# A change to a kernel

A Trainium2 kernel in Tile. Each change is traced through the code before it is run; then its result is given, and at the end why.

## The inputs

From the reference program:

~~~python
D_MODEL = 2048
BATCH = 1
SEQ = 512
DEPTH = 1
CHUNK = 64
Q_BLOCK = 128
SSM_WIDTH = 1024
SSM_GROUP = 16
SSM_GROUPS = SSM_WIDTH // SSM_GROUP
SSM_STATE = 64
ATTN_WIDTH = 1024
N_HEADS = 8
HEAD_DIM = ATTN_WIDTH // N_HEADS // 2
V_DIM = 2 * HEAD_DIM
IN_WIDTH = SSM_WIDTH + 3 * ATTN_WIDTH + 2 * D_MODEL
_FF_RAW = -(-8 * D_MODEL // 3)
D_FF = -(-_FF_RAW // 256) * 256
N_BUCKETS = 32
MAX_DISTANCE = 128
RMS_EPS = 1e-6
SUBLN_EPS = 1e-5
kernel_name = "hybrid_s5_diffattn_gated_block"
~~~

The reference program's inputs, by name, type and shape:

~~~text
x: float32 [1, 512, 2048]
norm1_w: float32 [1, 2048]
w_in: float32 [1, 2048, 8192]
lam_re: float32 [1, 64, 64]
lam_im: float32 [1, 64, 64]
log_step: float32 [1, 64]
ssm_b_re: float32 [1, 64, 64, 16]
ssm_b_im: float32 [1, 64, 64, 16]
ssm_c_re: float32 [1, 64, 16, 64]
ssm_c_im: float32 [1, 64, 16, 64]
ssm_d: float32 [1, 1024]
w_glu: float32 [1, 1024, 1024]
b_glu: float32 [1, 1024]
q_norm_w: float32 [1, 64]
k_norm_w: float32 [1, 64]
lambda_q1: float32 [1, 64]
lambda_k1: float32 [1, 64]
lambda_q2: float32 [1, 64]
lambda_k2: float32 [1, 64]
subln_w: float32 [1, 128]
w_proj_ssm: float32 [1, 1024, 2048]
w_proj_attn: float32 [1, 1024, 2048]
w_out: float32 [1, 2048, 2048]
rel_bias: float32 [32, 8]
norm2_w: float32 [1, 2048]
w_ffn_gate: float32 [1, 2048, 5632]
w_ffn_up: float32 [1, 2048, 5632]
w_ffn_down: float32 [1, 5632, 2048]
~~~

## The kernel

This version passes the check below. Parts that the changes do not touch are left out, as marked.

~~~python
import math
from contextlib import ExitStack, contextmanager
import concourse.bass as bass
import concourse.tile as tile
from concourse import mybir
from concourse.masks import make_identity
F32 = mybir.dt.float32
F32R = mybir.dt.float32r
I32 = mybir.dt.int32
AF = mybir.ActivationFunctionType
ALU = mybir.AluOpType
AX = mybir.AxisListType
PSUM = bass.MemoryType.PSUM
DRAM = bass.MemoryType.DRAM
P = 128
T = 512
D = 2048
NT = T // P
KD = D // P
SW = 1024
AW = 1024
DFF = 5632
NH = 8
NREL = 639
LAMBDA_INIT = 0.8 - 0.6 * math.exp(-0.3 * 0)
CK = 2
class Block:
    def __init__(self, ctx, tc, a):
        self.ctx, self.tc, self.nc, self.a = ctx, tc, tc.nc, a
        self.bands = [0, 10_000_000, 20_000_000]
        tc.cur_priority = self.bands[1]
        pool = lambda name, bufs, **kw: ctx.enter_context(tc.tile_pool(name=name, bufs=bufs, **kw))
        self.cst = pool("cst", 1)
        self.wp = pool("wp", 2)
        self.sl = pool("sl", 1)
        self.wk = pool("wk", 7)
        self.ps = pool("ps", 3, space=PSUM)
        self.dr = pool("dr", 1, space=DRAM)
        self.n = 0
    @contextmanager
    def band(self, i):
        old = self.tc.cur_priority
        self.tc.cur_priority = self.bands[i]
        yield
        self.bands[i] = self.tc.cur_priority
        self.tc.cur_priority = old
    def uid(self, s):
        self.n += 1
        return f"{s}_{self.n}"
    def work(self, shape=(P, T), dt=F32):
        return self.wk.tile(list(shape), dt, tag="wk", name=self.uid("wk"))
    def aux(self):
        return self.ps.tile([P, T], F32, tag="aux", bufs=3, name=self.uid("aux"))
    def slab(self, tag, shape, dt):
        return self.sl.tile(list(shape), dt, tag=tag, name=self.uid(tag))
    def constants(self):
        nc, a = self.nc, self.a
        self.ident = self.cst.tile([P, P], F32, name="ident")
        make_identity(nc, self.ident)
        self.mask = self.cst.tile([P, 4, 2, 16], F32, name="mask")
        nc.vector.memset(self.mask, 0.0)
        nc.vector.memset(self.mask[0:64, :, 0, :], 1.0)
        nc.vector.memset(self.mask[64:128, :, 1, :], 1.0)
        self.nmask = self.cst.tile([P, 4, 2, 16], F32, name="nmask")
        nc.vector.tensor_scalar(self.nmask, self.mask, -1.0, None, op0=ALU.mult)
        self.d_skip = self.cst.tile([P, SW // P], F32, name="d_skip")
        nc.sync.dma_start(self.d_skip, a["ssm_d"][0].rearrange("(t p) -> p t", p=P))
    def rsqrt(self, pool, v, n):
        nc = self.nc
        f = pool.tile([P, n], F32, tag=f"rs_f{n}", name=self.uid("rs"))
        yi = pool.tile([P, n], I32, tag=f"rs_i{n}", name=self.uid("rs"))
        t = pool.tile([P, n], F32, tag=f"rs_t{n}", name=self.uid("rs"))
        nc.vector.tensor_copy(f, v.bitcast(I32))
        nc.vector.tensor_scalar(yi, f, -0.5, 1597463007.0, op0=ALU.mult, op1=ALU.add)
        y = yi.bitcast(F32)
        for _ in range(3):
            nc.vector.tensor_tensor(t, y, y, op=ALU.mult)
            nc.vector.tensor_tensor(t, t, v, op=ALU.mult)
            nc.vector.tensor_scalar(t, t, -0.5, 1.5, op0=ALU.mult, op1=ALU.add)
            nc.vector.tensor_tensor(y, y, t, op=ALU.mult)
        return y
    def exp(self, pool, x, n):
        nc = self.nc
        new = lambda dt=F32: pool.tile([P, n], dt, name=self.uid("ex"))
# ... lines 85 to 111 left out
    def sincos(self, pool, th, n):
        nc = self.nc
        new = lambda: pool.tile([P, n], F32, name=self.uid("sc"))
        ts = nc.vector.tensor_scalar
        tt = nc.vector.tensor_tensor
        k, kh, r, q, z, sp, cp = new(), new(), new(), new(), new(), new(), new()
# ... lines 118 to 131 left out
        tt(sp, sp, z, op=ALU.mult)
        ts(sp, sp, -1.6666654611e-1, None, op0=ALU.add)
        tt(sp, sp, z, op=ALU.mult)
        tt(sp, sp, r, op=ALU.mult)
        tt(sp, sp, r, op=ALU.add)
# ... lines 137 to 143 left out
        f, f2, odd, even, sg = new(), new(), new(), new(), new()
# ... lines 145 to 151 left out
        tt(s, sp, even, op=ALU.mult)
# ... lines 153 to 155 left out
        tt(q, sp, odd, op=ALU.mult)
        tt(c, c, q, op=ALU.add)
        two = new()
        ts(two, f2, 4.0, None, op0=ALU.is_equal)
# ... lines 160 to 165 left out
    def s5_params(self):
        nc, a, tc = self.nc, self.a, self.tc
        NJ = 32
        keep = lambda name, shape=(P, NJ): self.cst.tile(list(shape), F32, name=name)
        ts, tt = nc.vector.tensor_scalar, nc.vector.tensor_tensor
        with tc.tile_pool(name="s5p", bufs=1) as pool:
            new = lambda: pool.tile([P, NJ], F32, name=self.uid("sp"))
            nat = pool.tile([NJ, 3, P], F32, name="s5nat")
            ls = pool.tile([NJ, 2], F32, name="s5ls")
            nc.sync.dma_start(nat[:, 0, :], a["lam_re"][0].rearrange("(j g) p -> j (g p)", g=2))
            nc.sync.dma_start(nat[:, 1, :], a["lam_im"][0].rearrange("(j g) p -> j (g p)", g=2))
            nc.sync.dma_start(ls, a["log_step"][0].rearrange("(j g) -> j g", g=2))
            nc.vector.tensor_copy(
                nat[:, 2, :].rearrange("j (g p) -> j g p", g=2), ls.unsqueeze(2).broadcast_to([NJ, 2, 64]))
            tp = self.aux()
            for i in range(3):
                nc.tensor.transpose(tp[:, i * NJ:(i + 1) * NJ], nat[:, i, :], self.ident[:NJ, :NJ])
            lr, li, lst = new(), new(), new()
            ts(lr, tp[:, 0:NJ], -1e-4, None, op0=ALU.min)
            nc.vector.tensor_copy(li, tp[:, NJ:2 * NJ])
            nc.vector.tensor_copy(lst, tp[:, 2 * NJ:3 * NJ])
# ... lines 187 to 215 left out
            tmp = pool.tile([P, NJ, 8], F32, name="s5tmp")
# ... lines 217 to 253 left out
    def s5_pools(self, stack):
        e = lambda name, bufs: stack.enter_context(self.tc.tile_pool(name=name, bufs=bufs))
        self.s5a = e("s5a", 1)
        self.s5w = e("s5w", 8)
        self.s5s = e("s5s", 8)
    def s5_weights(self, t):
# ... lines 260 to 262 left out
        br = pool.tile([P, 4, 16], F32, tag="br", name=self.uid("br"))
        bi = pool.tile([P, 4, 16], F32, tag="bi", name=self.uid("bi"))
        for dst, src in ((br, a["ssm_b_re"]), (bi, a["ssm_b_im"])):
# ... lines 266 to 268 left out
        bb = pool.tile([P, 2, 4, 16], F32, tag="bb", name=self.uid("bb"))
        q = pool.tile([P, 4, 16], F32, tag="bq", name=self.uid("bq"))
# ... lines 271 to 276 left out
        bh = pool.tile([P, 2, 4, 16], F32R, tag="bh", name=self.uid("bh"))
        bl = pool.tile([P, 2, 4, 16], F32, tag="bl", name=self.uid("bl"))
        nc.vector.tensor_copy(bh, bb)
        tt(bl, bb, bh.bitcast(F32), op=ALU.subtract)
        blk = pool.tile([P, 4, 2, 4, 32], F32, tag="blk", name=self.uid("blk"))
        for ri in range(2):
            for r in range(4):
                src = bh.bitcast(F32) if r % 2 == 0 else bl
                tt(blk[:, :, ri, r, :].rearrange("p q (g c) -> p q g c", g=2),
                   src[:, ri].unsqueeze(2).broadcast_to([P, 4, 2, 16]), self.mask, op=ALU.mult)
        BT = pool.tile([P, 4, 2, P], F32R, tag="BT", bufs=2, name=self.uid("BT"))
        for h in range(2):
            tp = self.aux()
            for q in range(2):
                for ri in range(2):
                    nc.tensor.transpose(tp[:, (2 * q + ri) * P:(2 * q + ri + 1) * P],
                                        blk[:, 2 * h + q, ri].rearrange("p r c -> p (r c)"), self.ident)
            nc.scalar.activation(BT[:, 2 * h:2 * h + 2].rearrange("p q r s -> p (q r s)"), tp, AF.Copy)
        cn = pool.tile([P, 2, 2, 64], F32, tag="cn", name=self.uid("cn"))
        for ri, src in enumerate((a["ssm_c_re"], a["ssm_c_im"])):
            for d in range(2):
                nc.gpsimd.dma_start(cn[:, ri, d, :], src[0, 8 * t:8 * t + 8].rearrange("g c p -> (g c) p"))
        CT = pool.tile([P, 2, P], F32, tag="CT", bufs=2, name=self.uid("CT"))
        tp = self.aux()
        for ri in range(2):
            nc.tensor.transpose(tp[:, ri * P:(ri + 1) * P], cn[:, ri].rearrange("p d s -> p (d s)"), self.ident)
            tt(CT[:, ri].rearrange("p (q g c) -> p q g c", q=4, g=2),
               tp[:, ri * P:(ri + 1) * P].rearrange("p (q g c) -> p q g c", q=4, g=2),
               self.mask if ri == 0 else self.nmask, op=ALU.mult)
        return BT, CT
    def s5_table(self, j):
        nc = self.nc
        c = self.s5w.tile([P, T], F32, tag="s5w", name=self.uid("c"))
        s = self.s5w.tile([P, T], F32, tag="s5w", name=self.uid("s"))
        nc.scalar.activation(c[:, 0:16], self.c16[:, j, :], AF.Copy)
        nc.scalar.activation(s[:, 0:16], self.s16[:, j, :], AF.Copy)
        for n, pc, ps, nps in self.pw:
            lo, hi = slice(0, n), slice(n, 2 * n)
            nc.scalar.activation(c[:, hi], c[:, lo], AF.Copy, scale=pc[:, j:j + 1])
            nc.scalar.activation(s[:, hi], s[:, lo], AF.Copy, scale=pc[:, j:j + 1])
            nc.vector.scalar_tensor_tensor(c[:, hi], s[:, lo], nps[:, j:j + 1], c[:, hi], op0=ALU.mult, op1=ALU.add)
            nc.vector.scalar_tensor_tensor(s[:, hi], c[:, lo], ps[:, j:j + 1], s[:, hi], op0=ALU.mult, op1=ALU.add)
        return c, s
    def s5_tile(self, t, u):
        nc = self.nc
        tt = nc.vector.tensor_tensor
        BT, CT = self.s5_weights(t)
        uh = self.s5w.tile([P, T], F32R, tag="s5w", name=self.uid("uh"))
        ul = self.s5w.tile([P, T], F32R, tag="s5w", name=self.uid("ul"))
        nc.scalar.activation(uh, u, AF.Copy)
        tt(ul, u, uh.bitcast(F32), op=ALU.subtract)
        ust = self.s5a.tile([P, 4, T], F32R, tag="ust", name=self.uid("ust"))
        for q in range(4):
            for r in range(4):
                nc.gpsimd.dma_start(ust[32 * r:32 * r + 32, q, :], (uh if r < 2 else ul)[32 * q:32 * q + 32, :])
        new = lambda: self.s5w.tile([P, T], F32, tag="s5w", name=self.uid("t"))
        states = []
        for q in range(4):
            j = 4 * t + q
            c, s = self.s5_table(j)
            bu = []
            for ri in range(2):
                b = self.aux()
                nc.tensor.matmul(b, BT[:, q, ri, :], ust[:, q, :], start=True, stop=True)
                bu.append(b)
            mag = self.mag[:, j:j + 1].broadcast_to([P, T])
            t1, t2 = new(), new()
            tt(t1, c, bu[0], op=ALU.mult)
# ... lines 345 to 352 left out
            sr = self.s5s.tile([P, T], F32, tag="s5s", name=self.uid("sr"))
            si = self.s5s.tile([P, T], F32, tag="s5s", name=self.uid("si"))
# ... lines 355 to 358 left out
            tt(t4, c, t3, op=ALU.mult)
            tt(si, si, t4, op=ALU.add)
            states.append((sr, si))
        y = self.aux()
        for ri in range(2):
            for q in range(4):
                nc.tensor.matmul(y[32 * q:32 * q + 32, :], CT[:, ri, 32 * q:32 * q + 32], states[q][ri],
                                 start=(ri == 0), stop=(ri == 1))
        nc.vector.scalar_tensor_tensor(u, u, self.d_skip[:, t:t + 1], y, op0=ALU.mult, op1=ALU.add)
    def wchunk(self, w, k0, c0):
        nc = self.nc
        with self.band(0):
            raw = self.wp.tile([P, CK, T], F32, tag="raw", bufs=3, name=self.uid("raw"))
            nc.sync.dma_start(raw, w[k0 * P:(k0 + CK) * P, c0:c0 + T].rearrange("(k p) c -> p k c", p=P))
            hi = self.wp.tile([P, CK, T], F32R, tag="whi", name=self.uid("whi"))
            lo = self.wp.tile([P, CK, T], F32R, tag="wlo", name=self.uid("wlo"))
            nc.scalar.activation(hi, raw, AF.Copy)
            nc.vector.tensor_tensor(lo, raw, hi.bitcast(F32), op=ALU.subtract)
        return hi, lo
    def linear(self, form, w, nk, c0, x, evac, k0=0):
        nc = self.nc
        acc = [self.ps.tile([P, T], F32, tag="lin", bufs=5, name=self.uid("lin")) for _ in range(4)]
        for kc in range(nk // CK):
            hi, lo = self.wchunk(w, k0 + kc * CK, c0)
            with self.band(2):
                for kk in range(CK):
                    k = kc * CK + kk
                    xh, xl = x(k)
                    for b in range(4):
                        bs = slice(b * P, (b + 1) * P)
                        if form == "A":
                            pairs = ((xh[:, bs], hi[:, kk, :]), (xh[:, bs], lo[:, kk, :]), (xl[:, bs], hi[:, kk, :]))
                        else:
                            pairs = ((hi[:, kk, bs], xh), (hi[:, kk, bs], xl), (lo[:, kk, bs], xh))
                        for i, (l, r) in enumerate(pairs):
                            nc.tensor.matmul(acc[b], l, r, start=(k == 0 and i == 0), stop=(k == nk - 1 and i == 2))
        for b in range(4):
            evac(b, acc[b])
    def split(self, hi, lo, x):
        self.nc.scalar.activation(hi, x, AF.Copy)
        self.nc.vector.tensor_tensor(lo, x, hi.bitcast(F32), op=ALU.subtract)
    def split_scaled(self, hi, lo, x, s):
        self.nc.scalar.activation(hi, x, AF.Copy, scale=s)
        self.nc.vector.scalar_tensor_tensor(lo, x, s, hi.bitcast(F32), op0=ALU.mult, op1=ALU.subtract)
    def column(self, name, src, n):
        t = self.cst.tile([P, n], F32, name=name)
        self.nc.sync.dma_start(t, src.rearrange("(k p) -> p k", p=P))
        return t
    def norm1(self):
        nc, a = self.nc, self.a
        x = a["x"][0].rearrange("(i p) d -> i p d", p=P)
        xs = [self.slab(tag, (P, 2, D), F32) for tag in ("s5", "s7")]
        for i in range(NT):
            nc.sync.dma_start(xs[i // 2][:, i % 2, :], x[i])
        w1 = self.column("norm1_w", a["norm1_w"][0], KD)
        self.hT = [(self.slab("s1", (P, 8, T), F32R), self.slab("s3", (P, 8, T), F32R)),
                   (self.slab("s2", (P, 8, T), F32R), self.slab("s4", (P, 8, T), F32R))]
        ss = self.cst.tile([P, NT, 4], F32, name="ss1")
        for i in range(NT):
            xi = xs[i // 2][:, i % 2, :]
            for c in range(4):
                nc.scalar.activation(self.work(), xi[:, c * T:(c + 1) * T], AF.Square, accum_out=ss[:, i, c:c + 1])
            v = self.cst.tile([P, 1], F32, name=f"v1_{i}")
            nc.vector.tensor_reduce(v, ss[:, i, :], op=ALU.add, axis=AX.X)
            nc.vector.tensor_scalar(v, v, 1.0 / D, 1e-6, op0=ALU.mult, op1=ALU.add)
            r = self.rsqrt(self.cst, v, 1)
            nc.vector.tensor_scalar(xi, xi, r, None, op0=ALU.mult)
        for k in range(KD):
            tp = self.aux()
            for i in range(NT):
                nc.tensor.transpose(tp[:, i * P:(i + 1) * P], xs[i // 2][:, i % 2, k * P:(k + 1) * P], self.ident)
            hi, lo = self.hT[k // 8]
            self.split_scaled(hi[:, k % 8, :], lo[:, k % 8, :], tp, w1[:, k:k + 1])
    def pair(self, parts):
        return lambda k: (parts[k // 8][0][:, k % 8, :], parts[k // 8][1][:, k % 8, :])
    def attn_consts(self):
        nc, a = self.nc, self.a
        c = lambda name, shape: self.cst.tile(list(shape), F32, name=name)
        self.qw, self.kw, self.sw = c("qw", (P, 1)), c("kw", (P, 1)), c("sw", (P, 1))
        for dst, src in ((self.qw, a["q_norm_w"]), (self.kw, a["k_norm_w"])):
# ... lines 439 to 441 left out
        nc.vector.tensor_scalar(self.qw, self.qw, 0.125, None, op0=ALU.mult)
        nc.vector.tensor_scalar(self.sw, self.sw, 1.0 - LAMBDA_INIT, None, op0=ALU.mult)
        self.nlam = c("nlam", (P, 1))
        self.strip = self.dr.tile([NH, P, 640], F32, name="strip")
        with self.tc.tile_pool(name="ac", bufs=1) as pool:
            lam = pool.tile([P, 4, 64], F32, name="lam4")
            for i, n in enumerate(("lambda_q1", "lambda_k1", "lambda_q2", "lambda_k2")):
                nc.gpsimd.dma_start(lam[:, i, :], a[n][0:1, :].broadcast_to([P, 64]))
            pr = pool.tile([P, 2, 64], F32, name="lampr")
            l4 = lam.rearrange("p (m q) d -> p m q d", q=2)
            nc.vector.tensor_tensor(pr, l4[:, :, 0, :], l4[:, :, 1, :], op=ALU.mult)
            sm = pool.tile([P, 2], F32, name="lamsm")
            nc.vector.tensor_reduce(sm, pr, op=ALU.add, axis=AX.X)
            e = self.exp(pool, sm, 2)
            nc.vector.tensor_tensor(self.nlam, e[:, 1:2], e[:, 0:1], op=ALU.subtract)
            nc.vector.tensor_scalar(self.nlam, self.nlam, -LAMBDA_INIT, None, op0=ALU.add)
            oh = pool.tile([32, 640], F32, name="onehot")
            rb = pool.tile([32, NH], F32, name="relb")
            nc.gpsimd.dma_start(oh, a["onehot"])
            nc.gpsimd.dma_start(rb, a["rel_bias"])
            row = pool.tile([NH, 640], F32, name="row")
            for c0 in (0, 320):
                tp = self.aux()
                nc.tensor.matmul(tp[:NH, :320], rb, oh[:, c0:c0 + 320], start=True, stop=True)
                nc.vector.tensor_copy(row[:, c0:c0 + 320], tp[:NH, :320])
            nc.gpsimd.dma_start(self.strip, row.unsqueeze(1).broadcast_to([NH, P, 640]))
    def attn_pools(self, stack):
        e = lambda name, bufs: stack.enter_context(self.tc.tile_pool(name=name, bufs=bufs))
        self.at = e("at", 2)
        self.aw = e("aw", 6)
    def awork(self, shape=(P, T)):
        return self.aw.tile(list(shape), F32, tag="aw", name=self.uid("aw"))
    def bias_tile(self, h):
        nc = self.nc
        t = self.at.tile([P, T], F32, tag="bias", bufs=4, name=self.uid("bias"))
        s = self.strip[h]
        nc.gpsimd.dma_start(t, bass.AP(tensor=s.tensor, offset=s.offset + 127, ap=[[639, P], [1, T]]))
        nc.vector.memset(t[0:64, 448:512], -1e30)
        return t
    def qk_evac(self, out, w):
        nc = self.nc
        def evac(i, ps):
            z = self.awork()
            with self.band(0):
                nc.scalar.activation(z, ps, AF.Copy)
            sq = self.awork()
            nc.scalar.activation(sq, z, AF.Square)
            v = self.at.tile([P, 8], F32, tag="v8", name=self.uid("v8"))
            nc.vector.tensor_reduce(v, sq.rearrange("p (g d) -> p g d", d=64), op=ALU.add, axis=AX.X)
            nc.vector.tensor_scalar(v, v, 1.0 / 64, 1e-6, op0=ALU.mult, op1=ALU.add)
            r = self.rsqrt(self.at, v, 8)
            nc.vector.tensor_tensor(z.rearrange("p (g d) -> p g d", d=64), z.rearrange("p (g d) -> p g d", d=64),
                                    r.unsqueeze(2).broadcast_to([P, 8, 64]), op=ALU.mult)
            tp = self.aux()
            for h in range(4):
                nc.tensor.transpose(tp[:, h * P:(h + 1) * P], z[:, h * P:(h + 1) * P], self.ident)
            nc.scalar.activation(out[:, :, i * P:(i + 1) * P], tp.rearrange("p (h t) -> p h t", h=4), AF.Copy, scale=w)
        return evac
    def attention(self, half, qT, kT, v, oT):
        nc = self.nc
        small = lambda n: self.at.tile([P, n], F32, tag=f"a{n}", bufs=4, name=self.uid("as"))
        bias = [self.bias_tile(4 * half + h) for h in range(4)]
        for i in range(NT):
            W = P * (i + 1)
            o = self.awork()
            for h in range(4):
                s, mx, z = [], small(2), small(2)
                for m in range(2):
                    ms = slice(64 * m, 64 * m + 64)
                    sp = self.aux()
                    nc.tensor.matmul(sp[:, :W], qT[ms, h, i * P:(i + 1) * P], kT[ms, h, 0:W], start=True, stop=True)
                    sb = self.awork()
                    nc.vector.tensor_tensor_reduce(sb[:, :W], sp[:, :W], bias[h][:, T - W:T], 1.0, -3.0e38,
                                                   op0=ALU.add, op1=ALU.max, accum_out=mx[:, m:m + 1])
                    s.append(sb)
                nc.vector.tensor_scalar(mx, mx, -1.0, None, op0=ALU.mult)
                for m in range(2):
                    nc.scalar.activation(s[m][:, :W], s[m][:, :W], AF.Exp, bias=mx[:, m:m + 1], accum_out=z[:, m:m + 1])
                rz = small(2)
                nc.vector.reciprocal(rz, z)
                nc.vector.tensor_tensor(rz[:, 1:2], rz[:, 1:2], self.nlam, op=ALU.mult)
                nc.vector.tensor_scalar(s[0][:, :W], s[0][:, :W], rz[:, 0:1], None, op0=ALU.mult)
                nc.vector.scalar_tensor_tensor(s[0][:, :W], s[1][:, :W], rz[:, 1:2], s[0][:, :W], op0=ALU.mult, op1=ALU.add)
                tp = self.aux()
                for kt in range(i + 1):
                    nc.tensor.transpose(tp[:, kt * P:(kt + 1) * P], s[0][:, kt * P:(kt + 1) * P], self.ident)
                pT = s[1]
                nc.scalar.activation(pT[:, :W], tp[:, :W], AF.Copy)
                op = self.aux()
                for kt in range(i + 1):
                    nc.tensor.matmul(op[:, :P], pT[:, kt * P:(kt + 1) * P],
                                     v[:, kt, (4 * half + h) * P:(4 * half + h + 1) * P], start=(kt == 0), stop=(kt == i))
                nc.scalar.activation(o[:, h * P:(h + 1) * P], op[:, :P], AF.Copy)
            sq = self.awork()
            nc.scalar.activation(sq, o, AF.Square)
            vv = small(4)
            nc.vector.tensor_reduce(vv, sq.rearrange("p (h d) -> p h d", h=4), op=ALU.add, axis=AX.X)
            nc.vector.tensor_scalar(vv, vv, 1.0 / P, 1e-5, op0=ALU.mult, op1=ALU.add)
            r = self.rsqrt(self.at, vv, 4)
            nc.vector.tensor_tensor(o.rearrange("p (h d) -> p h d", h=4), o.rearrange("p (h d) -> p h d", h=4),
                                    r.unsqueeze(2).broadcast_to([P, 4, P]), op=ALU.mult)
            tp = self.aux()
            for h in range(4):
                nc.tensor.transpose(tp[:, h * P:(h + 1) * P], o[:, h * P:(h + 1) * P], self.ident)
            nc.scalar.activation(sq, tp, AF.Copy, scale=self.sw)
            nc.gpsimd.dma_start(oT[4 * half:4 * half + 4, :, i * P:(i + 1) * P].rearrange("h e t -> e h t"),
                                sq.rearrange("p (h t) -> p h t", h=4))
    def build(self, out):
        nc, a, tc = self.nc, self.a, self.tc
# ... lines 551 to 556 left out
        w_in = a["w_in"][0]
        hx = self.pair(self.hT)
        y = self.slab("s5", (P, 8, T), F32)
        def u_evac(cg):
            def evac(b, ps):
                with self.band(0):
                    nc.scalar.activation(y[:, 4 * cg + b, :], ps, AF.Copy)
            return evac
# ... lines 565 to 571 left out
        gates = self.dr.tile([32, P, T], F32, name="gates")
        def gate_evac(cg):
            def evac(b, ps):
                g = self.work()
                with self.band(0):
                    nc.scalar.activation(g, ps, AF.Sigmoid)
                nc.gpsimd.dma_start(gates[4 * cg + b], g)
            return evac
# ... lines 580 to 582 left out
        def v_evac(cg):
            def evac(b, ps):
                with self.band(0):
                    nc.scalar.activation(v[:, b, cg * T:(cg + 1) * T], ps, AF.Copy)
            return evac
        for cg in range(2):
            self.linear("A", w_in, KD, 3072 + cg * T, hx, v_evac(cg))
        r2 = ExitStack()
        self.attn_pools(r2)
        oT = self.dr.tile([NH, P, T], F32, name="oT")
        for half in range(2):
            qT = self.at.tile([P, 4, T], F32, tag="qT", name=self.uid("qT"))
            kT = self.at.tile([P, 4, T], F32, tag="kT", name=self.uid("kT"))
            self.linear("A", w_in, KD, 1024 + half * T, hx, self.qk_evac(qT, self.qw))
            self.linear("A", w_in, KD, 2048 + half * T, hx, self.qk_evac(kT, self.kw))
            self.attention(half, qT, kT, v, oT)
        r2.close()
        yh, yl = self.slab("s1", (P, 8, T), F32R), self.slab("s3", (P, 8, T), F32R)
        for t in range(8):
            nc.scalar.activation(y[:, t, :], y[:, t, :], AF.Gelu_apprx_tanh)
        for t in range(8):
            self.split(yh[:, t, :], yl[:, t, :], y[:, t, :])
        gh, gl = self.slab("s2", (P, 8, T), F32R), self.slab("s4", (P, 8, T), F32R)
        def glu_evac(cg):
            def evac(b, ps):
                t = 4 * cg + b
                g = self.work()
                with self.band(0):
                    nc.scalar.activation(g, ps, AF.Sigmoid, bias=bglu[:, t:t + 1])
                nc.vector.tensor_tensor(g, g, y[:, t, :], op=ALU.mult)
                self.split(gh[:, t, :], gl[:, t, :], g)
            return evac
        for cg in range(2):
            self.linear("B", a["w_glu"][0], 8, cg * T, self.pair([(yh, yl)]), glu_evac(cg))
        ms = [self.slab("s1", (P, 8, T), F32), self.slab("s3", (P, 8, T), F32)]
        def gate(idx):
            g = self.work()
            nc.gpsimd.dma_start(g, gates[idx])
            return g
        def ssm_evac(cg):
            g = [gate(4 * cg + b) for b in range(4)]
            def evac(b, ps):
                t = 4 * cg + b
                with self.band(0):
                    nc.vector.tensor_tensor(ms[t // 8][:, t % 8, :], ps, g[b], op=ALU.mult)
            return evac
        for cg in range(4):
            self.linear("B", a["w_proj_ssm"][0], 8, cg * T, self.pair([(gh, gl)]), ssm_evac(cg))
        late = self.ctx.enter_context(tc.tile_pool(name="late", bufs=1))
        def lslab(tag, shape, dt):
            return late.tile(list(shape), dt, tag=tag, name=self.uid(tag))
        of = self.slab("s5", (P, NH, T), F32)
# ... lines 635 to 639 left out
        m = [(self.slab("s2", (P, 8, T), F32R), self.slab("s4", (P, 8, T), F32R)),
             (lslab("s8", (P, 8, T), F32R), lslab("s9", (P, 8, T), F32R))]
        def attn_evac(cg):
            g = [gate(16 + 4 * cg + b) for b in range(4)]
            def evac(b, ps):
                t = 4 * cg + b
                with self.band(0):
                    nc.vector.tensor_tensor(g[b], ps, g[b], op=ALU.mult)
                nc.vector.tensor_tensor(g[b], g[b], ms[t // 8][:, t % 8, :], op=ALU.add)
                self.split(m[t // 8][0][:, t % 8, :], m[t // 8][1][:, t % 8, :], g[b])
            return evac
        for cg in range(4):
            self.linear("B", a["w_proj_attn"][0], 8, cg * T, self.pair([(oh, ol)]), attn_evac(cg))
        x2 = [self.slab("s5", (P, NT, 1024), F32), self.slab("s1", (P, NT, 1024), F32)]
        xv = a["x"][0].rearrange("(i p) d -> p i d", p=P)
        for s in range(2):
            nc.sync.dma_start(x2[s], xv[:, :, s * 1024:(s + 1) * 1024])
        x2s = lambda cg, i: x2[cg // 2][:, i, (cg % 2) * T:(cg % 2 + 1) * T]
        ss = self.cst.tile([P, NT, 4], F32, name="ss2")
        h2 = [(self.slab("s7", (P, 8, T), F32R), lslab("s6", (P, 8, T), F32R)),
              (self.slab("s3", (P, 8, T), F32R), self.slab("s2", (P, 8, T), F32R))]
        def out_evac(cg):
            def evac(i, ps):
                with self.band(0):
                    nc.vector.tensor_tensor(x2s(cg, i), x2s(cg, i), ps, op=ALU.add)
                nc.scalar.activation(self.work(), x2s(cg, i), AF.Square, accum_out=ss[:, i, cg:cg + 1])
            return evac
        for cg in range(4):
            self.linear("A", a["w_out"][0], KD, cg * T, self.pair(m), out_evac(cg))
            for kk in range(4):
                k = 4 * cg + kk
                tp = self.aux()
                for i in range(NT):
                    nc.tensor.transpose(tp[:, i * P:(i + 1) * P], x2s(cg, i)[:, kk * P:(kk + 1) * P], self.ident)
                self.split_scaled(h2[k // 8][0][:, k % 8, :], h2[k // 8][1][:, k % 8, :], tp, w2[:, k:k + 1])
        v2 = self.cst.tile([P, NT], F32, name="v2")
        nc.vector.tensor_reduce(v2, ss, op=ALU.add, axis=AX.X)
        nc.vector.tensor_scalar(v2, v2, 1.0 / D, 1e-6, op0=ALU.mult, op1=ALU.add)
        r2 = self.rsqrt(self.cst, v2, NT)
        ones = self.cst.tile([P, P], F32, name="ones")
        nc.vector.memset(ones, 1.0)
        R = self.cst.tile([P, T], F32, name="R")
        tp = self.aux()
        for i in range(NT):
            dg = self.work((P, P))
            nc.vector.tensor_scalar(dg, self.ident, r2[:, i:i + 1], None, op0=ALU.mult)
            nc.tensor.matmul(tp[:, i * P:(i + 1) * P], ones, dg, start=True, stop=True)
        nc.vector.tensor_copy(R, tp)
        h2x = self.pair(h2)
        ncg = DFF // T
        ov = out[0].rearrange("(i p) d -> i p d", p=P)
        for c0 in range(0, ncg, 2):
            cgs = range(c0, min(c0 + 2, ncg))
            last = c0 + 2 >= ncg
            act = (self.slab("s4", (P, 8, T), F32R), lslab("s8", (P, 8, T), F32R))
            for cg in cgs:
                sg = [self.work() for _ in range(4)]
                def g_evac(b, ps):
                    with self.band(0):
                        nc.vector.tensor_tensor(sg[b], ps, R, op=ALU.mult)
                    nc.scalar.activation(sg[b], sg[b], AF.Silu)
                def u_evac(b, ps):
                    t = 4 * (cg - c0) + b
                    u = self.work()
                    with self.band(0):
                        nc.vector.tensor_tensor(u, ps, R, op=ALU.mult)
                    nc.vector.tensor_tensor(u, u, sg[b], op=ALU.mult)
                    self.split(act[0][:, t, :], act[1][:, t, :], u)
                self.linear("B", a["w_ffn_gate"][0], KD, cg * T, h2x, g_evac)
                self.linear("B", a["w_ffn_up"][0], KD, cg * T, h2x, u_evac)
            for oc in range(4):
                def d_evac(i, ps):
                    with self.band(0):
                        nc.vector.tensor_tensor(x2s(oc, i), x2s(oc, i), ps, op=ALU.add)
                    if last:
                        nc.sync.dma_start(ov[i, :, oc * T:(oc + 1) * T], x2s(oc, i))
                self.linear("A", a["w_ffn_down"][0], 4 * len(cgs), oc * T, self.pair([act]), d_evac, k0=4 * c0)
_INS = ["x", "norm1_w", "w_in", "lam_re", "lam_im", "log_step", "ssm_b_re", "ssm_b_im", "ssm_c_re", "ssm_c_im",
# ... lines 718 to 720 left out
def _onehot(np):
    starts = [0, 1, 2, 3, 4, 5, 6, 7, 8, 12, 16, 23, 32, 46, 64, 91]
    m = np.zeros((32, 640), np.float32)
    for r in range(NREL):
        rel = r - 511
        b = max(i for i, s in enumerate(starts) if s <= abs(rel))
        m[b + (16 if rel > 0 else 0), r] = 1.0
    return m
def kernel(**inputs):
# ... lines 730 to 734 left out
    for name in _INS + ["onehot"]:
        arr = _onehot(_np) if name == "onehot" else _np.ascontiguousarray(inputs[name])
        arrays[f"in_{name}_dram"] = arr
        aps[name] = nc.dram_tensor(f"in_{name}_dram", arr.shape, mybir.dt.from_np(arr.dtype), kind="ExternalInput").ap()
    out = nc.dram_tensor("out_0_dram", (1, T, D), F32, kind="ExternalOutput").ap()
    with tile.TileContext(nc) as tc:
        with ExitStack() as ctx:
            Block(ctx, tc, aps).build(out)
    r = _run(nc, [arrays], core_ids=[0])
    return r.results[0]["out_0_dram"]
~~~

## The check

Each version is built for the chip and then run in the instruction-level simulator with its race detector on. The run must end, and the outputs must be finite and agree with the reference within bounds. A version can fail by a data race, a semaphore race, a deadlock, NaN or inf, wrong values, a read of memory that it has not written, or a refusal by the build. The simulator fills memory that was never written with NaN and refuses most reads of bytes that still belong to an earlier tile. Tile gives a tile its slot at its first write; tiles of one tag take their slots in the order in which the code first writes them, while other ready work may be reordered; a deadlock over slots is found when the kernel is built. The race detector takes semaphore waits and drains, with what follows from them, as order. Queue order serves between TensorE's matmuls and transposes, except in the row-tile case below; on another engine it does not order a compute instruction's write after an earlier compute instruction's read, whatever the distance. It also counts as data races, when nothing orders them, two engines on one PSUM bank and 32-partition quadrant, reads included; two matmuls from different row tiles of one tiling mode into one bank and quadrant; and two Pool instructions in which different Q7 cores both read or both write the same 16 partitions, the cores being counted from each operand's start partition. A wait on an engine's compute instruction covers its earlier compute instructions. Most reads of SBUF or PSUM bytes last written under another tensor's name are refused, padding included.

## Change 1, to the kernel above

~~~diff
--- before.py
+++ after.py
@@ -33,8 +33,8 @@
         self.cst = pool("cst", 1)
         self.wp = pool("wp", 2)
         self.sl = pool("sl", 1)
-        self.wk = pool("wk", 7)
-        self.ps = pool("ps", 3, space=PSUM)
+        self.wk = pool("wk", 5)
+        self.ps = pool("ps", 1, space=PSUM)
         self.dr = pool("dr", 1, space=DRAM)
         self.n = 0
     @contextmanager
@@ -49,8 +49,10 @@
         return f"{s}_{self.n}"
     def work(self, shape=(P, T), dt=F32):
         return self.wk.tile(list(shape), dt, tag="wk", name=self.uid("wk"))
-    def aux(self):
-        return self.ps.tile([P, T], F32, tag="aux", bufs=3, name=self.uid("aux"))
+    def bank(self, tag):
+        return self.ps.tile([P, T], F32, tag=tag, bufs={"lin": 4, "S": 2}.get(tag, 1), name=self.uid(tag))
+    def any_bank(self, k):
+        return self.bank("SSTO"[k % 4])
     def slab(self, tag, shape, dt):
         return self.sl.tile(list(shape), dt, tag=tag, name=self.uid(tag))
     def constants(self):
@@ -64,7 +66,7 @@
         self.nmask = self.cst.tile([P, 4, 2, 16], F32, name="nmask")
         nc.vector.tensor_scalar(self.nmask, self.mask, -1.0, None, op0=ALU.mult)
         self.d_skip = self.cst.tile([P, SW // P], F32, name="d_skip")
-        nc.sync.dma_start(self.d_skip, a["ssm_d"][0].rearrange("(t p) -> p t", p=P))
+        nc.gpsimd.dma_start(self.d_skip, a["ssm_d"][0].rearrange("(t p) -> p t", p=P))
     def rsqrt(self, pool, v, n):
         nc = self.nc
         f = pool.tile([P, n], F32, tag=f"rs_f{n}", name=self.uid("rs"))
@@ -172,12 +174,12 @@
             new = lambda: pool.tile([P, NJ], F32, name=self.uid("sp"))
             nat = pool.tile([NJ, 3, P], F32, name="s5nat")
             ls = pool.tile([NJ, 2], F32, name="s5ls")
-            nc.sync.dma_start(nat[:, 0, :], a["lam_re"][0].rearrange("(j g) p -> j (g p)", g=2))
-            nc.sync.dma_start(nat[:, 1, :], a["lam_im"][0].rearrange("(j g) p -> j (g p)", g=2))
-            nc.sync.dma_start(ls, a["log_step"][0].rearrange("(j g) -> j g", g=2))
+            nc.gpsimd.dma_start(nat[:, 0, :], a["lam_re"][0].rearrange("(j g) p -> j (g p)", g=2))
+            nc.gpsimd.dma_start(nat[:, 1, :], a["lam_im"][0].rearrange("(j g) p -> j (g p)", g=2))
+            nc.gpsimd.dma_start(ls, a["log_step"][0].rearrange("(j g) -> j g", g=2))
             nc.vector.tensor_copy(
                 nat[:, 2, :].rearrange("j (g p) -> j g p", g=2), ls.unsqueeze(2).broadcast_to([NJ, 2, 64]))
-            tp = self.aux()
+            tp = self.bank("T")
             for i in range(3):
                 nc.tensor.transpose(tp[:, i * NJ:(i + 1) * NJ], nat[:, i, :], self.ident[:NJ, :NJ])
             lr, li, lst = new(), new(), new()
@@ -286,7 +288,7 @@
                    src[:, ri].unsqueeze(2).broadcast_to([P, 4, 2, 16]), self.mask, op=ALU.mult)
         BT = pool.tile([P, 4, 2, P], F32R, tag="BT", bufs=2, name=self.uid("BT"))
         for h in range(2):
-            tp = self.aux()
+            tp = self.bank("T")
             for q in range(2):
                 for ri in range(2):
                     nc.tensor.transpose(tp[:, (2 * q + ri) * P:(2 * q + ri + 1) * P],
@@ -297,7 +299,7 @@
             for d in range(2):
                 nc.gpsimd.dma_start(cn[:, ri, d, :], src[0, 8 * t:8 * t + 8].rearrange("g c p -> (g c) p"))
         CT = pool.tile([P, 2, P], F32, tag="CT", bufs=2, name=self.uid("CT"))
-        tp = self.aux()
+        tp = self.bank("T")
         for ri in range(2):
             nc.tensor.transpose(tp[:, ri * P:(ri + 1) * P], cn[:, ri].rearrange("p d s -> p (d s)"), self.ident)
             tt(CT[:, ri].rearrange("p (q g c) -> p q g c", q=4, g=2),
@@ -336,7 +338,7 @@
             c, s = self.s5_table(j)
             bu = []
             for ri in range(2):
-                b = self.aux()
+                b = self.bank("S")
                 nc.tensor.matmul(b, BT[:, q, ri, :], ust[:, q, :], start=True, stop=True)
                 bu.append(b)
             mag = self.mag[:, j:j + 1].broadcast_to([P, T])
@@ -359,7 +361,7 @@
             tt(t4, c, t3, op=ALU.mult)
             tt(si, si, t4, op=ALU.add)
             states.append((sr, si))
-        y = self.aux()
+        y = self.bank("O")
         for ri in range(2):
             for q in range(4):
                 nc.tensor.matmul(y[32 * q:32 * q + 32, :], CT[:, ri, 32 * q:32 * q + 32], states[q][ri],
@@ -377,7 +379,7 @@
         return hi, lo
     def linear(self, form, w, nk, c0, x, evac, k0=0):
         nc = self.nc
-        acc = [self.ps.tile([P, T], F32, tag="lin", bufs=5, name=self.uid("lin")) for _ in range(4)]
+        acc = [self.bank("lin") for _ in range(4)]
         for kc in range(nk // CK):
             hi, lo = self.wchunk(w, k0 + kc * CK, c0)
             with self.band(2):
@@ -402,14 +404,15 @@
         self.nc.vector.scalar_tensor_tensor(lo, x, s, hi.bitcast(F32), op0=ALU.mult, op1=ALU.subtract)
     def column(self, name, src, n):
         t = self.cst.tile([P, n], F32, name=name)
-        self.nc.sync.dma_start(t, src.rearrange("(k p) -> p k", p=P))
+        self.nc.gpsimd.dma_start(t, src.rearrange("(k p) -> p k", p=P))
         return t
     def norm1(self):
         nc, a = self.nc, self.a
         x = a["x"][0].rearrange("(i p) d -> i p d", p=P)
         xs = [self.slab(tag, (P, 2, D), F32) for tag in ("s5", "s7")]
-        for i in range(NT):
-            nc.sync.dma_start(xs[i // 2][:, i % 2, :], x[i])
+        with self.band(0):
+            for i in range(NT):
+                nc.sync.dma_start(xs[i // 2][:, i % 2, :], x[i])
         w1 = self.column("norm1_w", a["norm1_w"][0], KD)
         self.hT = [(self.slab("s1", (P, 8, T), F32R), self.slab("s3", (P, 8, T), F32R)),
                    (self.slab("s2", (P, 8, T), F32R), self.slab("s4", (P, 8, T), F32R))]
@@ -424,7 +427,7 @@
             r = self.rsqrt(self.cst, v, 1)
             nc.vector.tensor_scalar(xi, xi, r, None, op0=ALU.mult)
         for k in range(KD):
-            tp = self.aux()
+            tp = self.any_bank(k)
             for i in range(NT):
                 nc.tensor.transpose(tp[:, i * P:(i + 1) * P], xs[i // 2][:, i % 2, k * P:(k + 1) * P], self.ident)
             hi, lo = self.hT[k // 8]
@@ -461,10 +464,12 @@
             nc.gpsimd.dma_start(rb, a["rel_bias"])
             row = pool.tile([NH, 640], F32, name="row")
             for c0 in (0, 320):
-                tp = self.aux()
+                tp = self.bank("O")
                 nc.tensor.matmul(tp[:NH, :320], rb, oh[:, c0:c0 + 320], start=True, stop=True)
                 nc.vector.tensor_copy(row[:, c0:c0 + 320], tp[:NH, :320])
-            nc.gpsimd.dma_start(self.strip, row.unsqueeze(1).broadcast_to([NH, P, 640]))
+            one = self.dr.tile([NH, 640], F32, name="strip_row")
+            nc.gpsimd.dma_start(one, row)
+            nc.gpsimd.dma_start(self.strip, one.unsqueeze(1).broadcast_to([NH, P, 640]))
     def attn_pools(self, stack):
         e = lambda name, bufs: stack.enter_context(self.tc.tile_pool(name=name, bufs=bufs))
         self.at = e("at", 2)
@@ -478,61 +483,69 @@
         nc.gpsimd.dma_start(t, bass.AP(tensor=s.tensor, offset=s.offset + 127, ap=[[639, P], [1, T]]))
         nc.vector.memset(t[0:64, 448:512], -1e30)
         return t
-    def qk_evac(self, out, w):
-        nc = self.nc
-        def evac(i, ps):
-            z = self.awork()
-            with self.band(0):
-                nc.scalar.activation(z, ps, AF.Copy)
+    def qk_prep(self, src, w):
+        nc = self.nc
+        out = self.at.tile([P, 4, T], F32, tag="qk", bufs=4, name=self.uid("qk"))
+        v = self.at.tile([P, NT * 8], F32, tag="v8", name=self.uid("v8"))
+        grp = lambda t: t.rearrange("p (g d) -> p g d", d=64)
+        zs = []
+        for i in range(NT):
+            z = self.at.tile([P, T], F32, tag="z", bufs=4, name=self.uid("z"))
+            nc.gpsimd.dma_start(z, src[:, i, :])
             sq = self.awork()
             nc.scalar.activation(sq, z, AF.Square)
-            v = self.at.tile([P, 8], F32, tag="v8", name=self.uid("v8"))
-            nc.vector.tensor_reduce(v, sq.rearrange("p (g d) -> p g d", d=64), op=ALU.add, axis=AX.X)
-            nc.vector.tensor_scalar(v, v, 1.0 / 64, 1e-6, op0=ALU.mult, op1=ALU.add)
-            r = self.rsqrt(self.at, v, 8)
-            nc.vector.tensor_tensor(z.rearrange("p (g d) -> p g d", d=64), z.rearrange("p (g d) -> p g d", d=64),
-                                    r.unsqueeze(2).broadcast_to([P, 8, 64]), op=ALU.mult)
-            tp = self.aux()
+            nc.vector.tensor_reduce(v[:, 8 * i:8 * i + 8], grp(sq), op=ALU.add, axis=AX.X)
+            zs.append(z)
+        nc.vector.tensor_scalar(v, v, 1.0 / 64, 1e-6, op0=ALU.mult, op1=ALU.add)
+        r = self.rsqrt(self.at, v, NT * 8)
+        for i, z in enumerate(zs):
+            nc.vector.tensor_tensor(grp(z), grp(z), r[:, 8 * i:8 * i + 8].unsqueeze(2).broadcast_to([P, 8, 64]), op=ALU.mult)
+            tp = self.bank("T")
             for h in range(4):
                 nc.tensor.transpose(tp[:, h * P:(h + 1) * P], z[:, h * P:(h + 1) * P], self.ident)
             nc.scalar.activation(out[:, :, i * P:(i + 1) * P], tp.rearrange("p (h t) -> p h t", h=4), AF.Copy, scale=w)
-        return evac
-    def attention(self, half, qT, kT, v, oT):
-        nc = self.nc
-        small = lambda n: self.at.tile([P, n], F32, tag=f"a{n}", bufs=4, name=self.uid("as"))
+        return out
+    def attention(self, half, qk, v, oT):
+        nc = self.nc
+        small = lambda n: self.at.tile([P, n], F32, tag=f"a{n}", bufs=8, name=self.uid("as"))
         bias = [self.bias_tile(4 * half + h) for h in range(4)]
+        qT, kT = self.qk_prep(qk[half], self.qw), self.qk_prep(qk[2 + half], self.kw)
         for i in range(NT):
             W = P * (i + 1)
-            o = self.awork()
+            op = self.bank("O")
             for h in range(4):
                 s, mx, z = [], small(2), small(2)
+                if W <= 256:
+                    b = self.bank("S")
+                    sp = [b[:, 0:W], b[:, 256:256 + W]]
+                else:
+                    sp = [self.bank("S")[:, :W] for _ in range(2)]
                 for m in range(2):
                     ms = slice(64 * m, 64 * m + 64)
-                    sp = self.aux()
-                    nc.tensor.matmul(sp[:, :W], qT[ms, h, i * P:(i + 1) * P], kT[ms, h, 0:W], start=True, stop=True)
-                    sb = self.awork()
-                    nc.vector.tensor_tensor_reduce(sb[:, :W], sp[:, :W], bias[h][:, T - W:T], 1.0, -3.0e38,
+                    nc.tensor.matmul(sp[m], qT[ms, h, i * P:(i + 1) * P], kT[ms, h, 0:W], start=True, stop=True)
+                for m in range(2):
+                    sb = self.awork()[:, :W]
+                    nc.vector.tensor_tensor_reduce(sb, sp[m], bias[h][:, T - W:T], 1.0, -3.0e38,
                                                    op0=ALU.add, op1=ALU.max, accum_out=mx[:, m:m + 1])
                     s.append(sb)
                 nc.vector.tensor_scalar(mx, mx, -1.0, None, op0=ALU.mult)
                 for m in range(2):
-                    nc.scalar.activation(s[m][:, :W], s[m][:, :W], AF.Exp, bias=mx[:, m:m + 1], accum_out=z[:, m:m + 1])
+                    nc.scalar.activation(s[m], s[m], AF.Exp, bias=mx[:, m:m + 1], accum_out=z[:, m:m + 1])
                 rz = small(2)
                 nc.vector.reciprocal(rz, z)
                 nc.vector.tensor_tensor(rz[:, 1:2], rz[:, 1:2], self.nlam, op=ALU.mult)
-                nc.vector.tensor_scalar(s[0][:, :W], s[0][:, :W], rz[:, 0:1], None, op0=ALU.mult)
-                nc.vector.scalar_tensor_tensor(s[0][:, :W], s[1][:, :W], rz[:, 1:2], s[0][:, :W], op0=ALU.mult, op1=ALU.add)
-                tp = self.aux()
+                nc.vector.tensor_scalar(s[0], s[0], rz[:, 0:1], None, op0=ALU.mult)
+                nc.vector.scalar_tensor_tensor(s[0], s[1], rz[:, 1:2], s[0], op0=ALU.mult, op1=ALU.add)
+                tp = self.bank("T")
                 for kt in range(i + 1):
                     nc.tensor.transpose(tp[:, kt * P:(kt + 1) * P], s[0][:, kt * P:(kt + 1) * P], self.ident)
                 pT = s[1]
-                nc.scalar.activation(pT[:, :W], tp[:, :W], AF.Copy)
-                op = self.aux()
+                nc.scalar.activation(pT, tp[:, :W], AF.Copy)
                 for kt in range(i + 1):
-                    nc.tensor.matmul(op[:, :P], pT[:, kt * P:(kt + 1) * P],
+                    nc.tensor.matmul(op[:, h * P:(h + 1) * P], pT[:, kt * P:(kt + 1) * P],
                                      v[:, kt, (4 * half + h) * P:(4 * half + h + 1) * P], start=(kt == 0), stop=(kt == i))
-                nc.scalar.activation(o[:, h * P:(h + 1) * P], op[:, :P], AF.Copy)
-            sq = self.awork()
+            o, sq = self.awork(), self.awork()
+            nc.scalar.activation(o, op, AF.Copy)
             nc.scalar.activation(sq, o, AF.Square)
             vv = small(4)
             nc.vector.tensor_reduce(vv, sq.rearrange("p (h d) -> p h d", h=4), op=ALU.add, axis=AX.X)
@@ -540,7 +553,7 @@
             r = self.rsqrt(self.at, vv, 4)
             nc.vector.tensor_tensor(o.rearrange("p (h d) -> p h d", h=4), o.rearrange("p (h d) -> p h d", h=4),
                                     r.unsqueeze(2).broadcast_to([P, 4, P]), op=ALU.mult)
-            tp = self.aux()
+            tp = self.bank("T")
             for h in range(4):
                 nc.tensor.transpose(tp[:, h * P:(h + 1) * P], o[:, h * P:(h + 1) * P], self.ident)
             nc.scalar.activation(sq, tp, AF.Copy, scale=self.sw)
@@ -587,21 +600,28 @@
             return evac
         for cg in range(2):
             self.linear("A", w_in, KD, 3072 + cg * T, hx, v_evac(cg))
+        qk = self.dr.tile([4, P, NT, T], F32, name="qk")
+        def qk_evac(idx):
+            def evac(i, ps):
+                z = self.work()
+                with self.band(0):
+                    nc.scalar.activation(z, ps, AF.Copy)
+                nc.gpsimd.dma_start(qk[idx, :, i, :], z)
+            return evac
+        for idx in (0, 2, 1, 3):
+            self.linear("A", w_in, KD, 1024 + idx * T, hx, qk_evac(idx))
+        for t in range(8):
+            nc.scalar.activation(y[:, t, :], y[:, t, :], AF.Gelu_apprx_tanh)
         r2 = ExitStack()
         self.attn_pools(r2)
         oT = self.dr.tile([NH, P, T], F32, name="oT")
         for half in range(2):
-            qT = self.at.tile([P, 4, T], F32, tag="qT", name=self.uid("qT"))
-            kT = self.at.tile([P, 4, T], F32, tag="kT", name=self.uid("kT"))
-            self.linear("A", w_in, KD, 1024 + half * T, hx, self.qk_evac(qT, self.qw))
-            self.linear("A", w_in, KD, 2048 + half * T, hx, self.qk_evac(kT, self.kw))
-            self.attention(half, qT, kT, v, oT)
+            self.attention(half, qk, v, oT)
         r2.close()
         yh, yl = self.slab("s1", (P, 8, T), F32R), self.slab("s3", (P, 8, T), F32R)
         for t in range(8):
-            nc.scalar.activation(y[:, t, :], y[:, t, :], AF.Gelu_apprx_tanh)
-        for t in range(8):
-            self.split(yh[:, t, :], yl[:, t, :], y[:, t, :])
+            with self.band(0):
+                self.split(yh[:, t, :], yl[:, t, :], y[:, t, :])
         gh, gl = self.slab("s2", (P, 8, T), F32R), self.slab("s4", (P, 8, T), F32R)
         def glu_evac(cg):
             def evac(b, ps):
@@ -609,8 +629,8 @@
                 g = self.work()
                 with self.band(0):
                     nc.scalar.activation(g, ps, AF.Sigmoid, bias=bglu[:, t:t + 1])
-                nc.vector.tensor_tensor(g, g, y[:, t, :], op=ALU.mult)
-                self.split(gh[:, t, :], gl[:, t, :], g)
+                    nc.vector.tensor_tensor(g, g, y[:, t, :], op=ALU.mult)
+                    self.split(gh[:, t, :], gl[:, t, :], g)
             return evac
         for cg in range(2):
             self.linear("B", a["w_glu"][0], 8, cg * T, self.pair([(yh, yl)]), glu_evac(cg))
@@ -645,8 +665,8 @@
                 t = 4 * cg + b
                 with self.band(0):
                     nc.vector.tensor_tensor(g[b], ps, g[b], op=ALU.mult)
-                nc.vector.tensor_tensor(g[b], g[b], ms[t // 8][:, t % 8, :], op=ALU.add)
-                self.split(m[t // 8][0][:, t % 8, :], m[t // 8][1][:, t % 8, :], g[b])
+                    nc.vector.tensor_tensor(g[b], g[b], ms[t // 8][:, t % 8, :], op=ALU.add)
+                    self.split(m[t // 8][0][:, t % 8, :], m[t // 8][1][:, t % 8, :], g[b])
             return evac
         for cg in range(4):
             self.linear("B", a["w_proj_attn"][0], 8, cg * T, self.pair([(oh, ol)]), attn_evac(cg))
@@ -668,7 +688,7 @@
             self.linear("A", a["w_out"][0], KD, cg * T, self.pair(m), out_evac(cg))
             for kk in range(4):
                 k = 4 * cg + kk
-                tp = self.aux()
+                tp = self.any_bank(k)
                 for i in range(NT):
                     nc.tensor.transpose(tp[:, i * P:(i + 1) * P], x2s(cg, i)[:, kk * P:(kk + 1) * P], self.ident)
                 self.split_scaled(h2[k // 8][0][:, k % 8, :], h2[k // 8][1][:, k % 8, :], tp, w2[:, k:k + 1])
@@ -679,7 +699,7 @@
         ones = self.cst.tile([P, P], F32, name="ones")
         nc.vector.memset(ones, 1.0)
         R = self.cst.tile([P, T], F32, name="R")
-        tp = self.aux()
+        tp = self.bank("O")
         for i in range(NT):
             dg = self.work((P, P))
             nc.vector.tensor_scalar(dg, self.ident, r2[:, i:i + 1], None, op0=ALU.mult)
@@ -693,7 +713,8 @@
             last = c0 + 2 >= ncg
             act = (self.slab("s4", (P, 8, T), F32R), lslab("s8", (P, 8, T), F32R))
             for cg in cgs:
-                sg = [self.work() for _ in range(4)]
+                sg4 = lslab("s9", (P, 4, T), F32)
+                sg = [sg4[:, b, :] for b in range(4)]
                 def g_evac(b, ps):
                     with self.band(0):
                         nc.vector.tensor_tensor(sg[b], ps, R, op=ALU.mult)
@@ -737,7 +758,7 @@
         arrays[f"in_{name}_dram"] = arr
         aps[name] = nc.dram_tensor(f"in_{name}_dram", arr.shape, mybir.dt.from_np(arr.dtype), kind="ExternalInput").ap()
     out = nc.dram_tensor("out_0_dram", (1, T, D), F32, kind="ExternalOutput").ap()
-    with tile.TileContext(nc) as tc:
+    with tile.TileContext(nc, schedule_with_timeline_sim=True) as tc:
         with ExitStack() as ctx:
             Block(ctx, tc, aps).build(out)
     r = _run(nc, [arrays], core_ids=[0])
~~~

### Trace

**Step 1. The hunks in order.**
- Pools: `wk` 7→5, `ps` default 3→1.
- `aux` replaced by `bank(tag)`: lin 4, S 2, T 1, O 1; `any_bank(k)` cycles S, S, T, O.
- `d_skip`, `nat`, `ls`, `column` loads move from sync to gpsimd.
- `s5_params`, `s5_weights`: transposes use tag T.
- `s5_tile`: `bu` uses S, `y` uses O.
- `linear`: four `acc` on four lin slots.
- `norm1`: x loads in band 0; `tp = any_bank(k)`.
- `attn_consts`: O bank; `row` goes through DRAM tile `one` into `strip`.
- `qk_evac` becomes `qk_prep`: tags qk (4), z (4), v8 [P,32], `rsqrt` n=32, bank T.
- `attention`: `small` bufs 8; `op` one O bank per i; both score maps share one S tile when `W <= 256`; the score matmuls now stand back to back; `o` copied once.
- `build`: DRAM tile `qk`, four linears; Gelu moved earlier; splits into band 0.
- `w_out` transposes use `any_bank`; `R` uses O; `sg` becomes slices of `lslab("s9")`.
- `schedule_with_timeline_sim=True`.

**Step 2. PSUM count.** Each tile is [128,512] fp32, 2 KiB per partition, one bank. Before: aux 3 + lin 5 = 8. After: 4 + 2 + 1 + 1 = 8, which fits. Should a left-out part still call `self.aux()`, it cannot be seen; parts of `s5_params`, `s5_tile`, `s5_weights`, `attn_consts` and `kernel` are left out.

**Step 3. Can the smaller tags deadlock?**
- lin: `acc[0..3]` take four slots; the next linear's first write needs `evac(0)` done, which reads only that bank and SBUF.
- S in `s5_tile`: `bu[0]`, `bu[1]` live together, two slots; readers are vector ops of the same q.
- T in `s5_weights`: h=0 is read by the `BT` copy before h=1 is written, then `CT`. One slot serves in sequence.
- `any_bank`: k=0,1 → S, 2 → T, 3 → O, 15 → O; each is read by `split_scaled` alone.
No cycle is visible here.

**Step 4. `wk` at five.** `attn_evac(cg)` takes four gates, held until each evac finishes; the next cg's gates wait on those, and those evacs need no further `wk`. `ssm_evac` likewise. In the FFN `sg` left `wk`, so only `u` uses it. `sg4` on tag s9 follows `m[1][1]`, whose last reader is `w_out`; each `sg4` is released after `u_evac(3)`, before the next `g_evac` writes. Its size, 4·512·4 = 8 KiB, lies under the tag's 16 KiB. Closed.

**Step 5. SBUF during attention.** Pool `at` before: qT 2×8 + kT 2×8 + bias 4×2 = 40 KiB. After: qk 4×8 + z 4×2 + bias 8 = 48 KiB, plus small tiles. `wk` shrinks by 4 KiB. Net about +4 KiB plus small tags. The total cannot be formed, since `v` and other allocations are in left-out lines.

**Step 6. DRAM staging.** `qk[idx, :, i, :]` is written for idx 0,2,1,3 and i 0..3, columns 1024+idx·512: idx 0,1 are q, idx 2,3 are k, matching the old `1024 + half * T` and `2048 + half * T`. `qk_prep(qk[half])` reads `src[:, i, :]` under the same tile name, so Tile's read-after-write dependency applies. `one` is written by `dma_start(one, row)` and read by the next DMA as the same tile; only the source repeats. `strip` is still fully written.

**Step 7. `qk_prep`.** Four `z` are live until `r` is ready; the tag has four slots. `v[:, 8i:8i+8]` covers 0..32 before the `tensor_scalar`. `sq` comes from `aw` and is released by the reduce. The k call's `z` waits for the q call's transposes, which need only bank T. `out[:, :, i*P:(i+1)*P]` covers all 512 columns. The arithmetic is unchanged.

**Step 8. Score matmuls by hand.** `ms = slice(64*m, 64*m+64)`.
- i=0, W=128: `b = self.bank("S")`, `sp = [b[:, 0:128], b[:, 256:384]]`.
- i=1, W=256: `b[:, 0:256]`, `b[:, 256:512]`, again one tile.
- i=2 (384) and i=3 (512): two S tiles, two banks.

For m=0 the operands are `qT[0:64, h, ...]` and `kT[0:64, ...]`; for m=1 `qT[64:128]` and `kT[64:128]`. The Trainium skill, TensorE: Matmul & The Clock Gate, says the row tile position comes from where the operands start in SBUF, and that matmuls in distinct row groups run concurrently. So m=0 is row tile 0 and m=1 is row tile 64, both K=64, M=128, the same tiling mode. Both write partitions 0–127, all four quadrants of the single bank of `b`.

**Step 9. Does anything order the pair?** The loop `for m in range(2): nc.tensor.matmul(sp[m], ...)` issues them with nothing between. The readers, `tensor_tensor_reduce(sb, sp[m], ...)`, come in a second loop, so no vector read of the bank stands between the writes. The column ranges are disjoint, so m=1 has no data dependency on m=0. Both operands come from the same `qT` and `kT` tiles, so input waits do not tie m=1 to the completion of m=0. Tile gives two TensorE instructions queue order only, and the check excludes queue order across row tiles. The Trainium skill, PSUM — Partial Sum Buffer, states that different row tiles may not access one bank together, that software must synchronise them, and that disjoint columns do not avoid a collision. Before the change each m had its own `aux()` tile, hence its own bank. A scheduler interleaving could place another matmul between them, yet a later wait would have to cover m=0 itself, and the case arises for 2 halves × 2 values of i × 4 heads = 16 pairs. The first is half 0, i=0, h=0: a data race.

**Step 10. Written-bits.** Both score matmuls are single `start=True, stop=True`; the second clears bits, not data, so `sp[0]` stays readable. For `op`: head h runs kt=0..i with `start=(kt == 0)` into columns h·128. Head h+1's start would harm an open group, but writes into the same `op` bank are traced in program order, and all use K=128 from partition 0. `activation(o, op)` reads 512 columns, all written by h=0..3.

**Step 11. `aw` slots.** Per head two `sb`, `s[0]` released after the transposes and `s[1]` after the `op` matmuls; then `o`, `sq`. At most four needed of six. Slices `[:, :W]` are written before being read, and `pT = s[1]` overwrites after its last vector read under Tile's tracking.

**Step 12. Gelu move and bands.** Gelu still follows the S5 updates of `y` in program order and precedes `split`. Band changes alter priority, not dependencies. Whether `schedule_with_timeline_sim` is an accepted argument the Trainium skill does not say.

**Step 13. Weighing.** The build-time risks are SBUF space (small growth, total unknown), a slot deadlock (none found in steps 3, 4, 7, 11) and the new context argument. These would come first but are only possible. The row-tile pair into one S bank in step 9 follows from printed lines and is met at the first head of attention. The forecast is a data race on the shared S bank.

Verdict before the run: it fails with a data race (chance of passing: 10 in 100).

### Result

The version failed with a data race.

~~~text
PsumBankConflict: PSUM bank conflict (core 0): PE WRITE(S_1131_7217) and the earlier PE WRITE(S_1131_7217) both use PSUM bank 0, partitions 0-31, and nothing orders them: the earlier instruction is PE instruction #3136 and engine PE is only synchronized with PE instructions through #3125. PSUM collision: two Tensor Engine matmuls from different row tiles (stationary operands at SBUF partitions 0 and 64, tiling mode 64x128) write the same PSUM bank quadrant (partitions 0-127 and 0-127) without ordering. The PE array runs different row tiles of one tiling mode concurrently; on trn2 this is NRT error 1004 (PSUM_COLLISION) at 4 or more fp32 columns per matmul and silently wrong sums at 1-2 columns.
Prior Instruction I-7218 :  PE Matmult out=[dt.float32@S_1131_7217_set:[[512, 128], [1, 128]]] in=[dt.float32@qk_1111_7146_set:[[2048, 64], [1, 128]], dt.float32@qk_1094_7078_set:[[2048, 64], [1, 128]]] start_tensor_calc=True stop_tensor_calc=True tile_size=(64, 128) tile_position=(0, 0) 
Current Instruction I-7219 :  PE Matmult out=[dt.float32@S_1131_7217_set+256:[[512, 128], [1, 128]]] in=[dt.float32@qk_1111_7146_set+131072:[[2048, 64], [1, 128]], dt.float32@qk_1094_7078_set+131072:[[2048, 64], [1, 128]]] start_tensor_calc=True stop_tensor_calc=True tile_size=(64, 128) tile_position=(64, 0)  update:S[PE_49]+=2
~~~

## Trying a fix

Step 9 found it. `S_1131_7217` is the shared `b`: I-7218 is m=0, tile position (0, 0); I-7219 is m=1, at +256, position (64, 0). PE is synchronized only through #3125, short of #3136. Separate banks per map supply what ordering lacks.

~~~diff
--- before.py
+++ after.py
@@ -516,9 +516,5 @@
             for h in range(4):
                 s, mx, z = [], small(2), small(2)
-                if W <= 256:
-                    b = self.bank("S")
-                    sp = [b[:, 0:W], b[:, 256:256 + W]]
-                else:
-                    sp = [self.bank("S")[:, :W] for _ in range(2)]
+                sp = [self.bank("S")[:, :W] for _ in range(2)]
                 for m in range(2):
                     ms = slice(64 * m, 64 * m + 64)
~~~

Both row tiles now write different banks at every i, as the branch for i=2 and i=3 already did. A next head's matmul reuses an S slot only after the `tensor_tensor_reduce` that waited for its writer. PSUM stays at 4 + 2 + 1 + 1 = 8 banks and SBUF is unchanged. Two slots hold one head's pair without a cycle. What remains is a later fault that the early stop hid, in the `op` groups, the `s9` reuse or the DRAM staging; none is visible. Chance of passing: 85 in 100.

The patched version passed the check.

The pass confirms that separate S banks clear the named race, in the simulator only, as the patched version was not run on a chip. The patch cures the fault and needs no wait between the two matmuls of a pair. It gives up the shared bank at i=0 and i=1: each head now takes both S slots, so the next head's maps must wait for a freed slot. The printed lines show no other pair from different row tiles to mend.

## Why change 1 failed

The rule comes from the message and from the Trainium skill, PSUM — Partial Sum Buffer, which agree: different row tiles of one tiling mode must not write one bank and quadrant at once, and software must order them. Before the change, `sp = self.aux()` for each m protected the two matmuls. A chip would be harmed too: at 128 or 256 fp32 columns the same page gives PSUM_COLLISION, status 1004 (not run).

The trace in hindsight. Steps 8 and 9 decided it, and they hold.

The failing version already reached the simulator, so the doubts of steps 2, 5 and 12 are settled: no left-out line broke the build, SBUF fitted, and `schedule_with_timeline_sim` was accepted. No slot deadlock was found either. Steps 2 and 5 rested partly on left-out lines. The patched version keeps the shared `op` bank of step 10 and `wk` at five of step 4, and it passed, so both closures stand in the simulator. No second fault showed.

To carry over. When a change packs two matmul outputs into column ranges of one PSUM tile, check the SBUF start partitions of their operands. If they differ within one tiling mode, as with 0 and 64 at K=64, the matmuls are different row tiles. Where their outputs also share a 32-partition quadrant of the bank, they need separate banks, or a wait or an explicit drain between them, since disjoint columns and queue order do not protect them.
